# A change to a kernel

A Trainium2 kernel in raw Bass. Each change is traced through the code before it is run; then its result is given, and at the end why.

## The inputs

From the reference program:

~~~python
D_MODEL = 1024
BATCH = 1
SEQ = 1024
DEPTH = 1
DEC_BATCH = 8
DEC_SEQ = 8
PAST_LEN = 4096
PAGE_SIZE = 128
HEAD_DIM = 64
MIX_WIDTH = D_MODEL
RWKV_WIDTH = MIX_WIDTH // 2
ATTN_WIDTH = MIX_WIDTH - RWKV_WIDTH
RWKV_HEADS = RWKV_WIDTH // HEAD_DIM
ATTN_HEADS = ATTN_WIDTH // HEAD_DIM
DECAY_LORA = 32
AAA_LORA = 32
GATE_LORA = 96
RWKV_PROJ = 3 * RWKV_WIDTH + DECAY_LORA + AAA_LORA + GATE_LORA
IN_PROJ = RWKV_PROJ + 3 * ATTN_WIDTH
DILATED = ((128, 1), (512, 4), (2048, 16))
WIN_MAX = 2048
ROPE_THETA = 10000.0
N_GROUPS = 4
EXPERTS_PER_GROUP = 8
N_EXPERTS = N_GROUPS * EXPERTS_PER_GROUP
TOP_K_INNER = 2
EXPERT_FF = 256
PLE_DIM = 256
RMS_EPS = 1e-6
LNX_EPS = 1e-5 * HEAD_DIM
NEG_INF = -1e30
kernel_name = 'hymba_rwkv7_dilated_hmoe_step'
~~~

The reference program's inputs, by name, type and shape:

~~~text
x_prompt: float32 [1, 1024, 1024]
x_sample: float32 [8, 8, 1024]
cache_k_win: float32 [1, 8, 2048, 8, 64]
cache_v_win: float32 [1, 8, 2048, 8, 64]
state_wkv: float32 [1, 8, 8, 64, 64]
state_shift: float32 [1, 8, 1696]
p_prompt: float32 [1, 1, 1024, 256]
p_sample: float32 [1, 8, 8, 256]
norm_mix: float32 [1, 1024]
w_in: float32 [1, 1024, 3232]
mu_shift: float32 [1, 1696]
decay_w0: float32 [1, 512]
decay_w2: float32 [1, 32, 512]
iclr_a0: float32 [1, 512]
iclr_a2: float32 [1, 32, 512]
gate_g2: float32 [1, 96, 512]
k_k: float32 [1, 512]
k_a: float32 [1, 512]
r_k: float32 [1, 8, 64]
lnx_w: float32 [1, 512]
lnx_b: float32 [1, 512]
attn_out_norm: float32 [1, 512]
w_out: float32 [1, 1024, 1024]
norm_ffn: float32 [1, 1024]
router_group_w: float32 [1, 1024, 4]
router_group_b: float32 [1, 4]
router_expert_w: float32 [1, 1024, 32]
router_expert_b: float32 [1, 32]
expert_w_gate: float32 [1, 32, 1024, 256]
expert_w_up: float32 [1, 32, 1024, 256]
expert_w_down: float32 [1, 32, 256, 1024]
norm_ple: float32 [1, 1024]
ple_gate_w: float32 [1, 1024, 1024]
ple_proj: float32 [1, 256, 1024]
norm_final: float32 [1024]
~~~

## The kernel

This version passes the check below. Parts that the changes do not touch are left out, as marked.

~~~python
import numpy as np
import concourse.bass as bass
from concourse import mybir
from contextlib import ExitStack
D = 1024
KD = D // 128
S = 1024
NB, NT = 8, 8
TS = NB * NT
T = S + TS
CW = 64
NC = S // CW
NCH = NC + 1
H, E = 8, 64
RW = H * E
J = H // 2
LORA = 160
RP = 3 * RW + LORA
IP = RP + 3 * RW
TT = 9
CHUNKS = [(0, 352), (352, 352), (704, 384)]
# ... lines 22 to 52 left out
def raw_out(act, bank, n, raw, rows=128):
# ... lines 54 to 60 left out
def inputs(nc, g):
    with ExitStack() as ctx:
        sb = lambda n, s: ctx.enter_context(nc.sbuf_tensor(n, s, f32))
        sem = g.sems["inputs"].__getitem__
        bank = g.bank
# ... lines 66 to 70 left out
        edge, ends = g.edges[:, 3 * J:3 * J + 2, :], g.ends[:, 3 * J:3 * J + 2, :]
        rows = (128, 32)
        x_in = [sem(f"x{i}") for i in range(6)]
        squared, summed, meaned, rooted, normed, w_in, done, evac, tail, tail_evac, first, mixed, mixed_b, params = (
            sem(n) for n in NAMES["inputs"][6:])
        with nc.Block() as block:
# ... lines 77 to 100 left out
            def _(act):
                def squares(n, ks):
# ... lines 103 to 172 left out
            def _(dve):
# ... lines 174 to 212 left out
                samples(0).then_inc(mixed, 1)
# ... lines 214 to 218 left out
def rwkv(nc, g):
    with ExitStack() as ctx:
        sb = lambda n, s: ctx.enter_context(nc.sbuf_tensor(n, s, f32))
# ... lines 222 to 238 left out
        st, w0t = sb("st", [128, 2, E]), sb("w0t", [128, E])
# ... lines 240 to 243 left out
        bank = g.bank
# ... lines 245 to 250 left out
        sn = flat(wt[:, :, :])[:, 0:NB * E].rearrange("p (b e) -> p b e", b=NB)
        yT, cen, squares = kk, flat(xb[:, :, :]), tmp
# ... lines 253 to 262 left out
        PER = {"z": 10, "x": 10, "t": 8}
# ... lines 264 to 266 left out
        turned_piece = lambda n: (SUBS[n][0], min(SUBS[n][1], NC - SUBS[n][0]))
# ... lines 268 to 275 left out
        at = {z: x for x, z in enumerate(SLOTS)}
        hs = lambda hh: slice(64 * hh, 64 * hh + 64)
        qs = lambda hh, c: hs(hh if c % 2 == 0 else 1 - hh)
# ... lines 279 to 284 stand in the diff
        def jobs(j):
# ... lines 286 to 304 left out
        s = g.sems["rwkv"] | g.sems["early"]
# ... lines 306 to 311 left out
        with nc.Block() as block:
            @block.sync
            def _(sp):
# ... lines 315 to 329 left out
                load_wg(0)
# ... lines 331 to 348 stand in the diff
                        next_w3("r", jn)
# ... lines 350 to 352 left out
                    if jn == J - 1:
                        for q in "rkv":
                            sp.wait_ge(s[q + "_mm"], 3 * J)
# ... lines 356 to 365 stand in the diff
            @block.tensor
            def _(pe):
# ... lines 368 to 372 left out
                def spread(of, out, part):
                    for tt in range(4 * part, min(4 * part + 4, TT)):
                        n = rows_of(tt)
                        for h in range(2):
                            mm = pe.matmul(out[E * h:E * h + E, 128 * (tt % 4):128 * (tt % 4) + n],
# ... lines 378 to 385 left out
                def job(j, q, n, rows=range(KD)):
# ... lines 387 to 391 left out
                    if rows[0] == 0 and i >= 3:
                        qb, nb, pb = todo[i - 3]
                        if pb is None:
                            pe.wait_ge(s["t_ev"], nb + 1)
                        else:
                            pe.wait_ge(s[qb + "_ev"], 3 * pb + nb + 1)
                    elif rows[0] == 0 and j == J:
                        pe.wait_ge(s["t_ev"], 6)
# ... lines 400 to 410 left out
                def attention_part(h):
# ... lines 412 to 416 left out
                    if h == 0:
                        pe.wait_ge(g.qkv_in, 16)
                        pe.wait_ge(s["b_xev"], PER["x"] * J)
                        pe.wait_ge(s["b_tev"], PER["t"] * J)
                    if kd == 0 and at_ >= 3:
                        qb, nb, pb = todo[at_ - 3]
                        if pb is None:
                            pe.wait_ge(s["t_ev"], 3 * (qb == "h") + nb + 1)
# ... lines 425 to 427 left out
                    if kd == KD - 1:
                        mm.then_inc(s["t_mm"], 1)
                def slot(j, x):
# ... lines 431 to 470 left out
                    elif z[0] == "bonus":
                        a, w = CHUNKS[z[1]]
                        pe.wait_ge(s["a_rkr"], j + 1)
                        mm = pe.matmul(out[:, 0:w], g.headones[:, :], tmp[:, a:a + w], start=True, stop=True)
                    elif z[0] == "gm":
                        pe.wait_ge(s["a_bk"], j + 1)
# ... lines 477 to 485 left out
                    elif z[0] == "v":
                        pe.wait_ge(s["a_v"], j + 1)
# ... lines 488 to 515 left out
                def between(j):
                    jn, jp = after(j), before(j)
                    ahead, behind = jn is not None, jp is not None
# ... lines 519 to 526 left out
                    if 0 <= j < J:
                        pe.wait_ge(s["b_xev"], PER["x"] * (j + 1))
                        pe.wait_ge(s["b_tev"], PER["t"] * (j + 1))
                        pe.wait_ge(s["v_ev"], 3 * j + 3)
                    if ahead and j <= 0:
# ... lines 532 to 534 left out
                    for n in range(3):
                        if ahead and n:
# ... lines 537 to 555 stand in the diff
                        for part in range(3):
                            spread(stat, bank[NORM_SPREAD[part]], part).then_inc(s["d_bc"], 1)
                    for n in range(6):
                        if ahead:
                            job(j, "r", n // 2, halves[n % 2])
                        if behind and n == 1:
# ... lines 562 to 564 left out
                        if ahead and n == 1:
                            pe.wait_ge(s["a_sq"], jn + 1)
                            if behind:
                                pe.wait_ge(s["d_bcx"], 3 * jp + 1)
                            head_sums(tmp, bank[7]).then_inc(s["a_ss"], 1)
                        if ahead and n == 3:
                            pe.wait_ge(s["a_rec"], jn + 1)
                            if behind:
                                pe.wait_ge(s["d_bcx"], 3 * jp + 3)
                            for part in range(3):
                                spread(kstat, bank[KEY_SPREAD[part]], part).then_inc(s["a_nb"], 1)
# ... lines 576 to 580 left out
                def products_am(j):
                    pe.wait_ge(s["a_k"], j + 1)
# ... lines 583 to 595 left out
                def inverse_part(j, h):
# ... lines 597 to 600 left out
                    elif kind == "z":
                        pe.wait_ge(s["b_tev"], PER["t"] * j + 2 * (lv - 1) + sub + 1)
                    elif kind == "x":
                        if lv == 0:
                            pe.wait_ge(s["b_initx"], 2 * j + sub + 1)
                        pe.wait_ge(s["b_zev"], PER["z"] * j + 2 * lv + sub + 1)
                    else:
                        pe.wait_ge(s["b_xev"], PER["x"] * j + 2 * lv + sub + 1)
# ... lines 609 to 624 left out
                def step_u(j, c):
# ... lines 626 to 628 left out
                    if c < NC:
                        pe.wait_ge(s["c_sev"], (NC + 1) * j + c + 1)
# ... lines 631 to 635 left out
                    mm.then_inc(s["c_u"], 1)
# ... lines 637 to 639 left out
                    if c == 8:
                        pe.wait_ge(s["c_yev"], 2 * j + 1)
                    if c == NC:
                        pe.wait_ge(s["c_sev"], (NC + 1) * (j + 1))
                    for hh in range(2):
                        if c < NC:
                            pe.matmul(yout(c, hh), st[hs(hh), c % 2, :], query[hs(hh), c, :], start=True, stop=False)
                        else:
                            pe.matmul(yout(c, hh), g.ident[hs(hh), hs(hh)], w0s[hs(hh), 1, :, :], start=True, stop=False)
                def step_state(j, c):
                    pe.wait_ge(s["c_uev"], NCH * j + c + 1)
                    pe.wait_ge(s["c_uev1"], NCH * j + c + 1)
                    if c < NC:
                        for hh in range(2):
                            mm = pe.matmul(bank[2][hs(hh), SC], bkt[:, c, hh, :], uv[:, c, hh, :], start=False, stop=True)
                        mm.then_inc(s["c_s"], 1)
# ... lines 656 to 661 stand in the diff
                    def parts(n):
                        for h in todo[:n]:
# ... lines 664 to 675 left out
                    pe.wait_ge(s["a_query"], jp + 1)
# ... lines 677 to 679 left out
                    for c in range(NCH):
                        step_u(jp, c)
                        parts(1)
                        if j < J - 1 and c == 14:
                            pe.wait_ge(s["b_xev"], PER["x"] * (j + 1))
                            pe.wait_ge(s["b_tev"], PER["t"] * (j + 1))
# ... lines 686 to 698 left out
                        if j == J and c < 7:
                            attention_part(3 * KD + 2 * c + 1)
# ... lines 701 to 706 stand in the diff
                        mm = pe.matmul(bank[3][hs(hh), :], bkt[:, NC, hh, :], uvm[:, hh, :, :], start=True, stop=True)
                    mm.then_inc(s["c_s"], 1)
                pe.wait_ge(s["ready"], 1)
# ... lines 710 to 714 left out
            def _(act):
                def shift_out(j, q, n, b):
                    a, w = CHUNKS[n]
# ... lines 718 to 726 left out
                def attention_out(m):
                    i, n = m // 3, m % 3
                    a, w = CHUNKS[n]
                    act.wait_ge(s["t_mm"], m + 1)
                    act.activation((g.qr, g.kr)[i][:, a:a + w], bank[job_bank(J - 1, "qh"[i], n)][:, 0:w], ACT.Copy).then_inc(s["t_ev"], 1)
                def between(j):
                    jn, jp = after(j), before(j)
                    ahead, behind, own = jn is not None, jp is not None, 0 <= j < J
# ... lines 735 to 742 left out
                    def side(z):
# ... lines 744 to 746 left out
                        if z[0] == "start":
                            end = act.activation(w0s[:, :, :, :].rearrange("p a b t -> p b a t"),
                                                 b[:, 0:128].rearrange("p (b a t) -> p b a t", b=NB, a=2), ACT.Copy)
                        elif z[0] == "turn":
                            end = act.activation(w0t[:, :], b[:, 0:E], ACT.Copy)
                        elif z[0] in ("bk", "v"):
                            c0, c1 = 4 * z[1], min(4 * z[1] + 4, NCH)
                            if z[0] == "bk":
                                end = act.activation(bkt[:, c0:c1, :, :].rearrange("p c h e -> p (c h e)"), b[:, 0:128 * (c1 - c0)], ACT.Copy)
                            else:
                                for i in range(min(2, c1 - c0)):
                                    to = uv[64:128, c0 + i:c1:2, :, :].rearrange("p c h e -> p c (h e)")
                                    end = act.activation(to, b[64 * i:64 * i + 64, 0:128 * to.shape[1]].rearrange("p (c x) -> p c x", x=128), ACT.Copy)
# ... lines 760 to 766 stand in the diff
                        act.wait_ge(s["a_ar1"], j + 1)
                        act.activation(query[:, :, :], ar[:, :, 1, :], ACT.Copy).then_inc(s["a_query"], 1)
                    if ahead:
# ... lines 770 to 772 left out
                    if ahead and jn:
                        act.wait_ge(s["a_v"], jn)
                        act.wait_ge(s["a_rkr"], jn)
                        out("k", 0)
                    if ahead:
# ... lines 778 to 781 left out
                    if j == J - 1:
                        act.wait_ge(s["a_rkr"], J)
# ... lines 784 to 794 stand in the diff
                    if ahead and not jn:
# ... lines 796 to 798 left out
                    if ahead:
                        act.wait_ge(s["a_cum"], jn + 1)
                        act.activation(gain_before[:, :], cumb[:, :], ACT.Exp, scale=-LOGC)
                        out("k", 1)
                    if behind:
                        act.wait_ge(s["d_eps"], jp + 1)
                        act.activation(stat[:, :], stat[:, :], ACT.Sqrt).then_inc(s["d_root"], 1)
# ... lines 806 to 808 left out
                    if ahead:
# ... lines 810 to 812 left out
                        act.activation(gain[:, :], cum[:, :], ACT.Exp, scale=-LOGC).then_inc(s["a_exp"], 1)
                        act.wait_ge(s["a_kk"], jn + 1)
                        act.activation(tmp[:, :], kk[:, :], ACT.Square).then_inc(s["a_sq"], 1)
# ... lines 816 to 822 left out
                    if ahead:
                        act.wait_ge(s["a_max"], jn + 1)
                        act.activation(kstat[:, :], kstat[:, :], ACT.Sqrt).then_inc(s["a_root"], 1)
# ... lines 826 to 857 left out
                def steps(j):
                    for c in range(NCH):
                        act.wait_ge(s["c_u"], NCH * j + c + 1)
# ... lines 861 to 877 left out
            def _(dve):
# ... lines 879 to 890 left out
                        dve.tensor_copy(g.ends[:, J * KIND[q] + j, :], raw[:, S::NT + 1]).then_inc(s["ends"], 1)
# ... lines 892 to 902 left out
                    dve.tensor_tensor(cumb[:, :], cum[:, :], lw[:, :], ALU.subtract).then_inc(s["a_cum"], 1)
# ... lines 904 to 914 left out
                def between(j):
                    jn, jp = after(j), before(j)
                    ahead, behind, own = jn is not None, jp is not None, 0 <= j < J
# ... lines 918 to 960 left out
                        dve.tensor_scalar(stat[0:64, 16:18], bank[3][0:64, 16:18], 1.0 / E, LNX_EPS, ALU.mult, ALU.add).then_inc(s["d_eps"], 1)
# ... lines 962 to 971 left out
                    if behind:
                        for n, (a, w) in enumerate(SPANS):
                            dve.wait_ge(s["d_bc"], 3 * jp + n + 1)
                            dve.scalar_tensor_tensor(out=cen[:, a:a + w], in0=cen[:, a:a + w], scalar=param("lnx_w", jp),
                                                     in1=bank[NORM_SPREAD[n]][:, 0:w], op0=ALU.mult, op1=ALU.mult).then_inc(s["d_bcx"], 1)
# ... lines 977 to 980 left out
                    if behind:
                        dve.drain()
                        for n, (a, w) in enumerate(CHUNKS):
                            dve.wait_ge(s["g_mm"], 3 * jp + n + 1)
                            dve.tensor_tensor(cen[:, a:a + w], cen[:, a:a + w], bank[job_bank(j, "g", n)][:, 0:w], ALU.mult).then_inc(s["g_ev"], 1)
                    if ahead:
                        dve.wait_ge(s["a_ss"], jn + 1)
                        dve.tensor_scalar(kstat[:, 0:16], bank[7][:, 0:16], 1e-24, None, ALU.max)
                        dve.tensor_scalar(kstat[0:64, 16:18], bank[7][0:64, 16:18], 1e-24, None, ALU.max).then_inc(s["a_max"], 1)
# ... lines 990 to 992 left out
                    if ahead:
                        dve.wait_ge(s["a_root"], jn + 1)
                        dve.reciprocal(kstat[:, :], kstat[:, :]).then_inc(s["a_rec"], 1)
                    if own:
                        pairs(3)
                    if ahead:
                        for n, (a, w) in enumerate(SPANS):
                            dve.wait_ge(s["a_nb"], 3 * jn + n + 1)
                            dve.tensor_tensor(kk[:, a:a + w], kk[:, a:a + w], bank[KEY_SPREAD[n]][:, 0:w], ALU.mult).then_inc(s["a_nbx"], 1)
# ... lines 1002 to 1010 left out
                    if ahead:
                        if own:
                            wait_made(dve, j, at[("v", 4)])
                            dve.wait_ge(s["a_query"], j + 1)
                        dve.drain()
                        dve.wait_ge(s["a_exp"], jn + 1)
                        dve.scalar_tensor_tensor(out=ar[:, :, 0, :], in0=c3(kk[:, :]), scalar=-1.0, in1=c3(gain_before[:, :]), op0=ALU.mult, op1=ALU.mult)
                        dve.tensor_tensor(bk[:, :, 0, :], c3(tmp[:, :]), c3(gain_inv[:, :]), ALU.mult).then_inc(s["a_k"], 1)
                        dve.tensor_tensor(bk[:, :, 1, :], c3(k[:, :]), c3(gain_inv[:, :]), ALU.mult).then_inc(s["a_bk"], 1)
# ... lines 1020 to 1022 left out
                        dve.tensor_tensor(ar[:, :, 1, :], c3(r[:, :]), c3(gain[:, :]), ALU.mult).then_inc(s["a_ar1"], 1)
                        dve.scalar_tensor_tensor(out=tmp[:, :], in0=r[:, :], scalar=param("r_k", jn), in1=k[:, :], op0=ALU.mult, op1=ALU.mult).then_inc(s["a_rkr"], 1)
                        shift_in(jn, "v", 0)
                        shift_in(jn, "v", 1)
                def first_parts(j):
                    cs = lambda sub: slice(8 * sub, 8 * sub + 8)
                    x = xa[j % 2]
                    for sub in range(2):
# ... lines 1031 to 1033 left out
                        dve.tensor_tensor(x[:, cs(sub), :], b3(bank[MB[sub]], 8), br(g.m_level[:, 0, :], 8), ALU.mult)
                        dve.tensor_tensor(alow[:, cs(sub), :], b3(bank[EB[sub]], 8), br(g.m_low[:, 0, :], 8), ALU.mult)
# ... lines 1036 to 1042 stand in the diff
                    for sub in range(2):
                        dve.tensor_tensor(xb[:, cs(sub), :], xb[:, cs(sub), :], br(g.m_eye[:, :], 8), ALU.add).then_inc(s["b_initx"], 1)
                def inverse_out(j, h):
                    sub, lv, kind = h % 2, level(h), kind_of(h)
                    ev, od = b3(bank[EB[sub]], 4), b3(bank[OB[sub]], 4)
                    dve.wait_ge(s["b_" + kind], PER[kind] * j + 2 * lv + sub + 1)
# ... lines 1049 to 1060 left out
                def inverse_and_steps(j):
                    jp = before(j)
                    todo = list(range(PARTS)) if j < J else []
                    def parts(n):
                        for h in todo[:n]:
                            inverse_out(j, h)
# ... lines 1067 to 1073 stand in the diff
                        shift_in(j, "v", 2).then_inc(s["a_v"], 1)
                    if jp is None:
                        parts(PARTS)
                        return
                    for c in range(NCH):
                        dve.wait_ge(s["c_u"], NCH * jp + c + 1)
                        dve.tensor_copy(uv[0:64, c, 1, :], bank[1][0:64, 0:E]).then_inc(s["c_uev1"], 1)
                        parts(1)
                        if c < NC:
                            dve.wait_ge(s["c_s"], (NC + 1) * jp + c + 1)
                            dve.tensor_scalar(st[:, (c + 1) % 2, :], bank[2][:, SC], chunk_gain[:, jp % 2, c:c + 1], None, ALU.mult).then_inc(s["c_sev"], 1)
                        parts(1)
                    dve.drain()
                    dve.wait_ge(s["c_uev"], NCH * (jp + 1))
                    dve.wait_ge(s["c_y"], NCH * (jp + 1))
# ... lines 1089 to 1091 left out
                    last.then_inc(s["c_um"], 1)
                    dve.wait_ge(s["c_s"], (NC + 1) * (jp + 1))
                    dve.tensor_tensor(sn[:, :, :], bank[3][:, :].rearrange("p (b e) -> p b e", b=NB), s0[jp % 2][:, :, :], ALU.add)
                    dve.drain()
                    dve.tensor_tensor(sn[:, :, :], sn[:, :, :], seq_gain[:, jp % 2, :].unsqueeze(2).broadcast_to([128, NB, E]), ALU.mult).then_inc(s["d_in"], 1)
# ... lines 1097 to 1101 left out
                dve.memset(raw_r[:, 0:1], 0.0).then_inc(s["ready"], 1)
# ... lines 1103 to 1107 left out
SCALE = E ** -0.5
NSEL = 1280
KB = NSEL // 128
def attention(nc, g):
# ... lines 1112 to 1119 stand in the diff
        qr, kr = g.qr[:, 0:T], g.kr
        vt = sb("vt", [128, TT, 128])
# ... lines 1122 to 1133 left out
        s = g.sems["attention"]
# ... lines 1135 to 1137 left out
        TURNS = [(0, 4), (4, 4), (8, 3)]
# ... lines 1139 to 1152 left out
        for x, z in enumerate(slots):
# ... lines 1154 to 1158 left out
        def wait_slot_read(pe, j, x):
            pe.wait_ge(free[x % 2], uses(x % 2) * j + x // 2 + 1)
# ... lines 1161 to 1168 stand in the diff
                for j in range(J):
                    sp.wait_ge(s["q_done"], 2 * j + 2)
                    sp.dma_start(g.o_kT[128 * j:128 * j + 128, :], kr[:, :]).then_inc(s["q_outs"], 16)
                    sp.wait_ge(s["v_ev"], 3 * j + 3)
                    sp.dma_start(g.o_v[0:S, :].rearrange("(t p) c -> p t c", p=128)[:, :, 128 * j:128 * j + 128], vt[:, 0:8, :]).then_inc(s["q_outs"], 16)
                    sp.dma_start(g.o_v[S:T, 128 * j:128 * j + 128], vt[0:64, 8, :]).then_inc(s["q_outs"], 16)
                    sp.wait_ge(s["d_scored"], j + 1)
                    sp.dma_start(g.cache[:, :], g.d_vcj[j]).then_inc(s["vc_in"], 16)
                    if j + 1 < J:
                        sp.wait_ge(s["v_mm"], 3 * j + 3)
                        sp.dma_start(w3[:, :, :, :], g.d_wqkv[j + 1]).then_inc(s["q_w"], 16)
# ... lines 1180 to 1196 stand in the diff
                pool.drain()
                pool.memset(qd[:, :, :, :], 0.0).then_inc(s["zeroed"], 1)
                g.clear(pool, "feed_forward")
            @block.tensor
            def _(pe):
                def project(j):
                    if j:
                        pe.wait_ge(s["q_w"], 16 * j)
                    else:
                        pe.wait_ge(g.qkv_in, 16)
                    for i in range(2 if j else 0):
                        for n, (a, w) in enumerate(CHUNKS):
                            if i and n:
                                pe.wait_ge(free[n - 1], uses(n - 1) * j)
                            for k in range(KD):
# ... lines 1212 to 1218 stand in the diff
                                if j:
                                    pe.wait_ge(s["q_ev"], 6 * (j - 1) + 3 * n + c + 1)
                                pe.matmul(bank[QK[n][c]][:, 0:w], rot[:, :], (qr, kr)[n][:, a:a + w], start=True, stop=True).then_inc(s["q_rot"], 1)
# ... lines 1222 to 1401 left out
            def _(dve):
# ... lines 1403 to 1463 left out
                def decode_pick(j):
# ... lines 1465 to 1467 left out
                    dve.wait_ge(s["d_valued"], j + 1)
# ... lines 1469 to 1479 stand in the diff
                    for i in range(8):
# ... lines 1481 to 1500 left out
G, EPG, NE, FF = 4, 8, 32, 256
# ... lines 1502 to 1506 left out
NW, NX = 4, 3
# ... lines 1508 to 1510 left out
TURNS = [(e,) for e in range(SINGLES - 4 * len(PAIRED))]
# ... lines 1512 to 1514 left out
IN_TURN = [e for places in TURNS for e in places]
load_of = {e: n for n, e in enumerate(IN_TURN)}
turn_of = lambda e: next(u for u, places in enumerate(TURNS) if e in places)
# ... lines 1518 to 1520 left out
WSIZE = 2 * KD * FF + 2 * D
def rows_of(t):
    return min(128, T - 128 * t)
def split_weights(x):
    gate, up, down = x[:, 0:KD * FF], x[:, KD * FF:2 * KD * FF], x[:, 2 * KD * FF:WSIZE]
# ... lines 1526 to 1539 left out
def feed_forward(nc, g):
    with ExitStack() as ctx:
        sb = lambda n, s, d=f32: ctx.enter_context(nc.sbuf_tensor(n, s, d))
        bank = g.bank
# ... lines 1544 to 1584 left out
        s = g.sems["feed_forward"]
        kept, w_in, wd_in, xg_in = ([s[f"{n}{i}"] for i in range(m)] for n, m in (("kept", 3), ("w", NW), ("wd", NW), ("x", NX)))
        LOADS = ((gain, g.d_ffn_gain), (wr, g.d_wr), (br, g.d_br), (upper, g.d_upper), (iota, g.d_iota),
                 (w4, g.d_w4), (w32, g.d_w32), (fixed, g.d_fixed), (i32t, g.d_i32t), (valid, g.d_valid), (tokv, g.d_tokv), (pad_a, g.d_pad_a))
        with nc.Block() as block:
            @block.sync
            def _(sp):
                for dst, src in LOADS:
                    if dst is i32t:
                        sp.wait_ge(s["summed"], 1)
                    sp.dma_start(dst, src).then_inc(s["consts"], 16)
# ... lines 1596 to 1598 left out
                for t in range(TT):
                    sp.wait_ge(s["xnorm"], t + 1)
                    sp.dma_start(g.xn[128 * t:128 * t + 128, :], xn[:, t % 3, :]).then_inc(kept[t % 3], 16)
# ... lines 1602 to 1608 left out
                for u in range(turn_of(IN_TURN[NE - NW - 1]) + 2):
                    for m in (load_of[e] + NW for e in TURNS[u]):
                        if m < NE:
                            which = sp.value_load(order[0:1, IN_TURN[m]:IN_TURN[m] + 1], min_val=0, max_val=NE - 1)
                            sp.wait_ge(s["up"], u + 1)
                            load_chosen_up(sp, g, weights[m % NW], which, w_in[m % NW])
                    for m in (load_of[e] + NW for e in TURNS[u - 1] if u):
                        if m < NE:
# ... lines 1617 to 1624 stand in the diff
                pool.memset(g.h[64:128, TT - 1, :], 0.0).then_inc(s["zeroed"], 1)
                for i in range(3):
                    pool.wait_ge(kept[i], 16 * len(range(i, TT, 3)))
                pool.wait_ge(s["idx"], 1)
                for u, places in enumerate(TURNS):
                    if u == next(n for n, places in enumerate(TURNS) if max(places) >= NW):
# ... lines 1631 to 1633 left out
                    for i, e in enumerate(places):
# ... lines 1635 to 1638 left out
            def _(pe):
                def project(t):
                    r = rows_of(t)
                    for part, rows in ((0, g.rwT), (1, g.attT)):
# ... lines 1643 to 1651 left out
                        for i in range(2):
                            if t:
                                pe.wait_ge(s["evicted"], 4 * (t - 1) + 2 * part + i + 1)
                            for k in range(J):
                                if t == 0 and i == 0:
                                    if part == 0:
                                        if k == 0:
                                            pe.wait_ge(g.rw_in, 32)
                                        pe.wait_ge(g.wo_in[k], 16)
                                    else:
                                        pe.wait_ge(s["gained"], k + 1)
                                mm = pe.matmul(bank[2 * part + i][:, :], rows[:, k, 128 * t:128 * t + 128], wo[:, J * part + k, 512 * i:512 * i + 512],
                                               start=(k == 0), stop=(k == J - 1))
# ... lines 1665 to 1714 left out
                def up(u):
# ... lines 1716 to 1739 left out
                def down(u):
# ... lines 1741 to 2056 left out
def later_passes(nc, g):
    with ExitStack() as ctx:
        sb = lambda n, s, d=f32: ctx.enter_context(nc.sbuf_tensor(n, s, d))
        bank = g.bank
# ... lines 2061 to 2183 left out
def finish(nc, g):
    with ExitStack() as ctx:
        sb = lambda n, s: ctx.enter_context(nc.sbuf_tensor(n, s, f32))
        sem = g.sems["finish"].__getitem__
        bank = g.bank
# ... lines 2189 to 2318 left out
CACHE_POSITIONS = [x for x in range(1536) if x % 16 < 8] + list(range(1536, 2048))
def masks():
# ... lines 2321 to 2336 left out
    rot = np.zeros((128, 128))
# ... lines 2338 to 2342 left out
    count = log_count(np.arange(128)[:, None] + (S - 128) - np.arange(S)[None, :])
    r = np.arange(128)
    mcache = log_count(2048 + (r % NT)[:, None] - np.array(CACHE_POSITIONS)[None, :])
    token = NT * (r // 16) + r % NT
    own = np.arange(TS)[None, :]
    mnew = np.where(token[:, None] // NT == own // NT, log_count(token[:, None] % NT - own % NT), -8e30)
# ... lines 2349 to 2356 left out
    return dict(routing, mcache=f(mcache), mnew=f(mnew), own_tok=f(token[:, None] == own), own_half=f(own_half), cos=f(np.cos(ang)), sin=f(np.sin(ang)), rot=f(rot), count=f(count), m_low=f(low), m_level=f(level), m_pair=f(pair), m_seq=f(mseq), m_eye=f(two(s == t)),
                keep=f(np.broadcast_to(keep, (128, T))), ones=f(np.ones((128, 128))), headones=f(p // E == q // E), ident=f(p == q),
                center=f((p == q) - (p // E == q // E) / E), headsel=f(p // E == np.arange(2)[None, :]))
def lay_out(i):
# ... lines 2361 to 2383 left out
    return dict(masks(), kcj=kcj, wqkv=wqkv, wrkv=wrkv, x=x, wout=c(a["w_out"][0]), ffn_gain=over(a["norm_ffn"][0]), final_gain=over(a["norm_final"]),
# ... lines 2385 to 2388 left out
                edges=c(edges), stT=c(a["state_wkv"][0].transpose(1, 3, 0, 2).reshape(RW, NB * E)))
OUTS = dict(ends=(128, 3 * J + 2, 1 + NB), pwkv=(RW, E), swkv=(RW, NB * E), kT=(RW, T), v=(T, RW), y=(T, D))
NAMES = dict(
# ... lines 2392 to 2402 stand in the diff
    feed_forward="summed meaned rooted gained projected evicted added zeroed squared f_meaned f_rooted consts xnorm turned evac logits lev "
                 "p_in shifted exped counted ranked placed found idx ordered p_done p_out "
                 "x_turned xev up silu gated h_turned h down yev stored0 stored1 kept0 kept1 kept2 w0 w1 w2 w3 wd0 wd1 wd2 wd3 x0 x1 x2",
    later_passes="tok_in zero_in scat idx_in x_in turned xev up silu h down yev stored w0 w1 rows combined y0 y1",
    finish="gain_in combined squared meaned rooted normed turned evac gates sigd updated y_squared y_meaned y_rooted y_ready outs y0 y1 y2 y3")
NAMES = {stage: names.split() for stage, names in NAMES.items()}
class Parts:
    def __init__(self):
        self.sems, self.held = {}, {}
    def take(self, nc, stage):
        self.held[stage] = ExitStack()
        self.sems[stage] = {n: self.held[stage].enter_context(nc.semaphore(f"{stage}_{n}")) for n in NAMES[stage]}
# ... lines 2415 to 2417 left out
    def clear(self, pool, *stages):
        for stage in stages:
            for semaphore in self.sems[stage].values():
                pool.sem_clear(semaphore)
def build(nc, g):
    with ExitStack() as ctx:
        sb = lambda n, s, d=f32: ctx.enter_context(nc.sbuf_tensor(n, s, d))
        g.bank = [ctx.enter_context(nc.psum_tensor(f"bank{i}", [128, 512], f32)) for i in range(8)]
        for stage in ("early", "kept", "inputs", "rwkv"):
# ... lines 2427 to 2432 stand in the diff
            def _(pool):
# ... lines 2434 to 2437 left out
        g.xn = nc.dram_tensor("xn_rows", (TT * 128, D), f32, kind="Internal").ap()
        g.rw = nc.dram_tensor("rw_rows", (RW, T), f32, kind="Internal").ap()
        g.yb = nc.dram_tensor("y_rows", (sum(CAPS), D), f32, kind="Internal").ap()
        g.yb2 = nc.dram_tensor("y_rows_later", (NE * CAP, D), f32, kind="Internal").ap()
        g.h = sb("h", [128, TT, D])
        g.ss = sb("ss", [128, TT])
        with ExitStack() as mix:
            sm = lambda n, s, d=f32: mix.enter_context(nc.sbuf_tensor(n, s, d))
# ... lines 2446 to 2451 stand in the diff
                g.constants = [(g.ident[:, :], g.d_ident)]
                g.headones, g.center, g.headsel = se("headones", [128, 128]), se("center", [128, 128]), se("headsel", [128, 2])
                g.m_low, g.m_level, g.m_pair = se("m_low", [128, 2, CW]), se("m_level", [128, 7, CW]), se("m_pair", [128, 2, 128])
                g.m_seq, g.m_eye, g.keep = se("m_seq", [128, NB]), se("m_eye", [128, CW]), se("keep", [128, T])
                g.constants += [(g.headones[:, :], g.d_headones), (g.center[:, :], g.d_center), (g.headsel[:, :], g.d_headsel), (g.m_low[:, :, :], g.d_m_low), (g.m_level[:, :, :], g.d_m_level),
                                (g.m_pair[:, :, :], g.d_m_pair), (g.m_seq[:, :], g.d_m_seq), (g.m_eye[:, :], g.d_m_eye), (g.keep[:, :], g.d_keep)]
                g.ends, g.edges = se("ends", [128, 3 * J + 2, 1 + NB]), se("edges", [128, 3 * J + 2, NB])
# ... lines 2459 to 2487 left out
def kernel(**inputs):
# ... lines 2489 to 2499 left out
    ends = np.asarray(r["out_ends"]).transpose(1, 0, 2).reshape(-1, 1 + NB)[:RP]
# ... lines 2501 to 2508 left out
~~~

## The check

Each version is built for the chip and then run in the instruction-level simulator with its race detector on. The run must end, and the outputs must be finite and agree with the reference within bounds. A version can fail by a data race, a semaphore race, a deadlock, NaN or inf, wrong values, a read of memory that it has not written, or a refusal by the build. The simulator fills memory that was never written with NaN and refuses most reads of bytes that still belong to an earlier tile.

## Change 1, to the kernel above

~~~diff
--- before.py
+++ after.py
@@ -279,6 +279,7 @@
         both = lambda x: x.rearrange("p a t -> p (a t)")
         SC = slice(448, 512)
         CENTER, NORM_SPREAD, KEY_SPREAD = (7, 2, 3), (7, 2, 3), (2, 3, 7)
+        center_bank = lambda j, n: bank[(7, 1, 0)[n] if j == J - 1 else CENTER[n]]
         param = lambda name, j: g.prm[:, PC[name] + j:PC[name] + j + 1]
         before = lambda j: j - 1 if j >= 1 else None
         after = lambda j: j + 1 if j + 1 < J else None
@@ -331,18 +332,26 @@
                 load_wg(1)
                 for j in range(-1, J + 1):
                     jn, jp = after(j), before(j)
+                    if j == J:
+                        sp.wait_ge(s["a_rkr"], J)
+                        sp.wait_ge(s["b_xev"], PER["x"] * J)
+                        sp.wait_ge(s["b_tev"], PER["t"] * J)
+                        sp.dma_start(g.cos, g.d_cos).then_inc(g.turn_in, 16)
+                        sp.dma_start(g.sin, g.d_sin).then_inc(g.turn_in, 16)
+                        sp.wait_ge(s["c_sev"], (NC + 1) * (J - 1) + NB + 4)
+                        sp.dma_start(g.rot, g.d_rot).then_inc(g.turn_in, 16)
                     if jp is not None:
                         sp.wait_ge(s["c_sev"], (NC + 1) * (jp + 1))
-                        sp.dma_start(g.o_pwkv[128 * jp:128 * jp + 128, :], st[:, NC % 2, :]).then_inc(s["c_outs"], 16)
+                        sp.dma_start(g.o_pwkv[128 * jp:128 * jp + 128, :], st[:, NC % 2, :]).then_inc(g.c_outs, 16)
                         sp.wait_ge(s["d_in"], jp + 1)
-                        sp.dma_start(g.o_swkv[128 * jp:128 * jp + 128, :], sn[:, :, :].rearrange("p b v -> p (b v)")).then_inc(s["c_outs"], 16)
+                        sp.dma_start(g.o_swkv[128 * jp:128 * jp + 128, :], sn[:, :, :].rearrange("p b v -> p (b v)")).then_inc(g.c_outs, 16)
                         if jp + 2 < J:
                             load_s0(jp + 2)
                     if jn is not None:
                         next_w3("k", jn)
                     if jp is not None:
                         sp.wait_ge(s["g_ev"], 3 * jp + 3)
-                        sp.dma_start(g.rw[128 * jp:128 * jp + 128, :], cen).then_inc(s["rw_out"], 16)
+                        sp.dma_start(g.rw[128 * jp:128 * jp + 128, :], cen).then_inc(g.rw_out, 16)
                         if jp + 2 < J:
                             load_wg(jp + 2)
                     if jn is not None:
@@ -356,10 +365,7 @@
                         sp.dma_start(g.w3[:, :], g.d_wqkv[0].rearrange("p k i c -> p (k i c)")).then_inc(g.qkv_in, 16)
                     if jn == J - 1:
                         sp.wait_ge(s["ends"], 3 * J)
-                        sp.dma_start(g.o_ends, g.ends[:, :, :]).then_inc(s["out_ends"], 16)
-                sp.wait_ge(s["out_ends"], 16)
-                sp.wait_ge(s["c_outs"], 32 * J)
-                sp.wait_ge(s["rw_out"], 16 * J)
+                        sp.dma_start(g.o_ends, g.ends[:, :, :]).then_inc(g.out_ends, 16)
             @block.gpsimd
             def _(pool):
                 g.clear(pool, "attention")
@@ -537,19 +543,15 @@
                             job(j, "w", n)
                             job(j, "a", n)
                         group(n)
-                    if behind:
-                        pe.wait_ge(s["c_yev"], 2 * (jp + 1))
-                        pe.wait_ge(s["c_last"], jp + 1)
-                        for n, (a, w) in enumerate(CHUNKS):
-                            if n == 2:
-                                pe.wait_ge(s["d_in"], jp + 1)
-                            pe.matmul(bank[CENTER[n]][:, 0:w], g.center[:, :], yT[:, a:a + w], start=True, stop=True).then_inc(s["d_mean"], 1)
+                    if behind and ahead or j == J - 1:
+                        centers(jp)
                     for n in range(6):
                         if ahead and j >= 0 and n >= 2:
                             job(j, "k", n // 2, halves[n % 2])
                         group(3 + n)
                         if behind and n == 3:
                             pe.wait_ge(s["d_sq"], 3 * jp + 3)
+                            pe.wait_ge(s["d_in"], jp + 1)
                             head_sums(squares, bank[3]).then_inc(s["d_var"], 1)
                     if behind:
                         pe.wait_ge(s["d_rec"], jp + 1)
@@ -656,6 +658,14 @@
                     for hh in range(2):
                         mm = pe.matmul(yout(c, hh), uv[:, c, hh, :], gm[:, c, hh, CW:128], start=False, stop=True)
                     mm.then_inc(s["c_y"], 1)
+                def centers(jp):
+                    for n, (a, w) in enumerate(CHUNKS):
+                        pe.wait_ge(s["c_yev"], 2 * jp + min(n + 1, 2))
+                        if n == 2:
+                            pe.wait_ge(s["c_last"], jp + 1)
+                            if jp < J - 1:
+                                pe.wait_ge(s["d_in"], jp + 1)
+                        pe.matmul(center_bank(jp, n)[:, 0:w], g.center[:, :], yT[:, a:a + w], start=True, stop=True).then_inc(s["d_mean"], 1)
                 def inverse_and_steps(j):
                     jp = before(j)
                     todo = list(range(PARTS)) if j < J else []
@@ -701,6 +711,8 @@
                     if j == J - 1:
                         attention_part(6)
                         attention_part(7)
+                    if j == J:
+                        centers(jp)
                     pe.wait_ge(s["c_um"], jp + 1)
                     pe.wait_ge(s["c_yev"], 2 * (jp + 1))
                     for hh in range(2):
@@ -760,7 +772,7 @@
                         else:
                             c0, m = SUBS[z[1]] if z[0] == "bv" else turned_piece(z[1])
                             if z == ("turned", 0) and behind:
-                                act.wait_ge(s["c_outs"], 32 * (jp + 1))
+                                act.wait_ge(g.c_outs, 32 * (jp + 1))
                             end = act.activation((bv if z[0] == "bv" else wt)[:, c0:c0 + m, :], b[:, 0:m * CW].rearrange("p (c x) -> p c x", c=m), ACT.Copy)
                         end.then_inc(free[x % 2], 1)
                     if own:
@@ -784,11 +796,11 @@
                         attention_out(0)
                     if behind:
                         if jp:
-                            act.wait_ge(s["rw_out"], 16 * jp)
+                            act.wait_ge(g.rw_out, 16 * jp)
                         for n, (a, w) in enumerate(CHUNKS):
                             act.wait_ge(s["d_mean"], 3 * jp + n + 1)
-                            act.activation(squares[:, a:a + w], bank[CENTER[n]][:, 0:w], ACT.Square)
-                            act.activation(cen[:, a:a + w], bank[CENTER[n]][:, 0:w], ACT.Copy).then_inc(s["d_sq"], 1)
+                            act.activation(squares[:, a:a + w], center_bank(jp, n)[:, 0:w], ACT.Square)
+                            act.activation(cen[:, a:a + w], center_bank(jp, n)[:, 0:w], ACT.Copy).then_inc(s["d_sq"], 1)
                     if own:
                         side(("bk", 0))
                         side(("v", 0))
@@ -1036,7 +1048,7 @@
                         dve.drain()
                         dve.tensor_tensor(x[:, cs(sub), :], x[:, cs(sub), :], br(g.m_eye[:, :], 8), ALU.add)
                         if sub == 0 and j >= 2:
-                            dve.wait_ge(s["rw_out"], 16 * (j - 1))
+                            dve.wait_ge(g.rw_out, 16 * (j - 1))
                         dve.tensor_tensor(xb[:, evens(sub), :], b3(bank[EB[sub]], 8)[:, 0:8:2, :], br(g.m_level[:, 5, :], 4), ALU.mult)
                         dve.tensor_tensor(xb[:, odds(sub), :], b3(bank[OB[sub]], 4), br(g.m_level[:, 5, :], 4), ALU.mult).then_inc(s["b_init"], 1)
                     dve.drain()
@@ -1067,7 +1079,7 @@
                         del todo[:n]
                     if jp is not None:
                         if jp:
-                            dve.wait_ge(s["c_outs"], 32 * jp)
+                            dve.wait_ge(g.c_outs, 32 * jp)
                         dve.memset(st[:, 0, :], 0.0).then_inc(s["c_sev"], 1)
                     if j < J:
                         first_parts(j)
@@ -1112,8 +1124,8 @@
     with ExitStack() as ctx:
         sb = lambda n, s: ctx.enter_context(nc.sbuf_tensor(n, s, f32))
         bank = g.bank
-        cos, sin = sb("cos", [128, T]), sb("sin", [128, T])
-        rot, count = sb("rot", [128, 128]), sb("count", [128, S])
+        cos, sin, rot = g.cos, g.sin, g.rot
+        count = sb("count", [128, S])
         mcache, mnew = sb("mcache", [128, NSEL]), sb("mnew", [128, TS])
         own_tok, own_half = sb("own_tok", [128, TS]), sb("own_half", [128, 2, 128])
         w3 = g.w3[:, :].rearrange("p (k i c) -> p k i c", i=3, k=KD)
@@ -1161,8 +1173,7 @@
         with nc.Block() as block:
             @block.sync
             def _(sp):
-                for dst, src in ((cos, g.d_cos), (sin, g.d_sin), (rot, g.d_rot), (count, g.d_count), (mcache, g.d_mcache),
-                                 (mnew, g.d_mnew), (own_tok, g.d_own_tok)):
+                for dst, src in ((count, g.d_count), (mcache, g.d_mcache), (mnew, g.d_mnew), (own_tok, g.d_own_tok)):
                     sp.dma_start(dst[:, :], src).then_inc(s["tables"], 16)
                 sp.dma_start(own_half[:, :, :], g.d_own_half).then_inc(s["tables"], 16)
                 sp.dma_start(g.cache[:, :], g.d_kcj[0]).then_inc(s["k_in"], 16)
@@ -1180,17 +1191,18 @@
                         sp.wait_ge(s["d_valued"], j + 1)
                         sp.dma_start(g.cache[:, :], g.d_kcj[j + 1]).then_inc(s["k_in"], 16)
                 sp.wait_ge(s["v_mm"], 3 * J)
-                sp.dma_start(g.rwT[:, 3:J, :], g.rw.rearrange("(j p) t -> p j t", p=128)[:, 3:J, :]).then_inc(g.rw_in, 16)
                 sp.dma_start(g.h[:, 0:8, :], g.d_x[0:S, :].rearrange("(t p) d -> p t d", p=128)).then_inc(g.x_in, 16)
                 sp.dma_start(g.h[0:TS, 8, :], g.d_x[S:T, :]).then_inc(g.x_in, 16)
                 sp.wait_ge(s["s_qk"], 8 * J)
                 sp.wait_ge(s["d_scored"], J)
                 sp.wait_ge(s["q_outs"], 48 * J)
-                sp.dma_start(g.rwT[:, 0:3, :], g.rw.rearrange("(j p) t -> p j t", p=128)[:, 0:3, :]).then_inc(g.rw_in, 16)
+                sp.wait_ge(g.rw_out, 16 * J)
+                sp.dma_start(g.rwT[:, :, :], g.rw.rearrange("(j p) t -> p j t", p=128)).then_inc(g.rw_in, 16)
                 sp.wait_ge(s["d_valued"], J)
                 for k in range(KD):
                     sp.dma_start(g.wo[:, k, :], g.d_wout[128 * k:128 * k + 128, :]).then_inc(g.wo_in[k], 16)
-                sp.wait_ge(s["q_outs"], 48 * J)
+                sp.wait_ge(g.c_outs, 32 * J)
+                sp.wait_ge(g.out_ends, 16)
             @block.gpsimd
             def _(pool):
                 pool.memset(vt[64:128, TT - 1, :], 0.0)
@@ -1212,7 +1224,7 @@
                                 mm = pe.matmul(bank[QK[i][n]][:, 0:w], w3[:, k, i, :], g.uT[:, k, a:a + w], start=(k == 0), stop=(k == KD - 1))
                             mm.then_inc(s["q_mm"], 1)
                     if j == 0:
-                        pe.wait_ge(s["tables"], 128)
+                        pe.wait_ge(g.turn_in, 48)
                     for n, (t0, m) in enumerate(VJ):
                         if n < 2:
                             for c, (a, w) in enumerate(CHUNKS):
@@ -1469,11 +1481,13 @@
                     dve.scalar_tensor_tensor(out=picked[:, :, :], in0=bank[2][:, 0:256].rearrange("p (a c) -> p a c", a=2), scalar=drtotal[:, 0:1],
                                              in1=own_half[:, :, :], op0=ALU.mult, op1=ALU.mult).then_inc(s["d_pick"], 1)
                 dve.wait_ge(s["zeroed"], 1)
-                dve.wait_ge(s["tables"], 128)
+                dve.wait_ge(g.turn_in, 48)
                 for j in range(J):
                     if j >= 2:
                         add_squares(j - 1)
                     rotate(j)
+                    if j == 0:
+                        dve.wait_ge(s["tables"], 80)
                     soften(j, 0)
                     soften(j, 1)
                     decode_soften(j)
@@ -1617,8 +1631,10 @@
                             which = sp.value_load(order[0:1, IN_TURN[m]:IN_TURN[m] + 1], min_val=0, max_val=NE - 1)
                             sp.wait_ge(s["down"], u)
                             load_chosen_down(sp, g, weights[m % NW], which, wd_in[m % NW])
-                sp.wait_ge(s["down"], turn_of(IN_TURN[NE - 3]) + 1)
+                sp.wait_ge(s["down"], turn_of(IN_TURN[NE - 4]) + 1)
                 for k in range(KD):
+                    if k == WSIZE // D:
+                        sp.wait_ge(s["up"], turn_of(IN_TURN[NE - 3]) + 1)
                     sp.dma_start(g.wp[:, k, :], g.d_pgate[128 * k:128 * k + 128, :]).then_inc(g.wp_in[k], 16)
             @block.gpsimd
             def _(pool):
@@ -2392,11 +2408,11 @@
     early="s_const k_mm w3_r w3_k w3_v wwa_in0 edges",
     inputs="x0 x1 x2 x3 x4 x5 squared summed meaned rooted normed w_in done evac tail tail_evac first mixed mixed_b params",
     rwkv="wwa_in1 wg_in0 wg_in1 s0_in0 s0_in1 v_mm r_mm w_mm a_mm g_mm k_ev v_ev r_ev w_ev a_ev g_ev "
-                 "ends out_ends a_cum a_kk a_sq a_ss a_max a_root a_rec a_nb a_nbx a_exp a_k a_bk a_v a_rkr a_ar1 a_query "
+                 "ends a_cum a_kk a_sq a_ss a_max a_root a_rec a_nb a_nbx a_exp a_k a_bk a_v a_rkr a_ar1 a_query "
                  "b_am b_init b_initx b_slot b_free0 b_free1 b_z b_zev b_x b_xev b_t b_tev "
-                 "c_u c_uev c_uev1 c_s c_sev c_y c_yev c_last c_um c_outs "
-                 "d_in d_mean d_sq d_var d_eps d_root d_rec d_bc d_bcx rw_out ready t_mm t_ev",
-    kept="qkv_in mixed_in rw_in wo0 wo1 wo2 wo3 wo4 wo5 wo6 wo7 wp0 wp1 wp2 wp3 wp4 wp5 wp6 wp7",
+                 "c_u c_uev c_uev1 c_s c_sev c_y c_yev c_last c_um "
+                 "d_in d_mean d_sq d_var d_eps d_root d_rec d_bc d_bcx ready t_mm t_ev",
+    kept="qkv_in mixed_in rw_in turn_in c_outs rw_out out_ends wo0 wo1 wo2 wo3 wo4 wo5 wo6 wo7 wp0 wp1 wp2 wp3 wp4 wp5 wp6 wp7",
     attention="tables q_w q_mm q_ev q_rot q_done qd_done v_mm v_ev q_outs k_in vc_in zeroed "
                  "s_qk s_neg s_exp s_rt s_slot s_free0 s_free1 s_pv s_oev sq_done "
                  "d_scored d_read d_raised d_exped d_valued d_pick",
@@ -2427,6 +2443,7 @@
             g.take(nc, stage)
         g.s_const = g.sems["early"]["s_const"]
         g.qkv_in, g.x_in, g.rw_in = (g.sems["kept"][n] for n in ("qkv_in", "mixed_in", "rw_in"))
+        g.turn_in, g.c_outs, g.rw_out, g.out_ends = (g.sems["kept"][n] for n in ("turn_in", "c_outs", "rw_out", "out_ends"))
         g.wo_in, g.wp_in = ([g.sems["kept"][f"{n}{k}"] for k in range(KD)] for n in ("wo", "wp"))
         with nc.Block() as block:
             @block.gpsimd
@@ -2446,6 +2463,8 @@
             g.w3 = sm("w3", [128, 3 * KD * 128])
             g.mixed = sm("mixed", [128, (2 * J + 1) * T])
             g.qr, g.kr = g.mixed[:, 0:T + 1 + NB], g.mixed[:, T + 1 + NB:2 * T + 1 + NB]
+            g.cos, g.sin = g.mixed[:, 3 * T:4 * T], g.mixed[:, 7 * T:8 * T]
+            g.rot = g.mixed[:, 2 * T + 1 + NB + NB * E:2 * T + 1 + NB + NB * E + 128]
             with ExitStack() as early:
                 se = lambda n, s, d=f32: early.enter_context(nc.sbuf_tensor(n, s, d))
                 g.uT = g.h[:, :, :].rearrange("p t d -> p (t d)")[:, 0:KD * T].rearrange("p (k t) -> p k t", k=KD)
~~~

### Trace

1. Hunks in order.
- `center_bank` gives (7, 1, 0) for pair J-1 and (7, 2, 3) otherwise.
- At j == J, SP loads cos, sin and rot into slices of `g.mixed`, on `turn_in`. `c_outs`, `rw_out` and `out_ends` become kept semaphores. Three closing SP waits of `rwkv` go.
- PE `centers` is factored out and runs early for the last pair. Head sums gain a `d_in` wait. ACT reads through `center_bank`.
- Attention drops its cos, sin and rot tensors. `tables` has five loads. The rwT load becomes one DMA, and `c_outs` and `out_ends` are waited at SP's end there.
- PE and DVE wait `turn_in` 48, and DVE waits `tables` 80 after `rotate(0)`.
- `feed_forward` loads `wp` after different waits.
- Names and views are declared to match.

2. Counts. `tables` covers count, mcache, mnew, own_tok and own_half, 5 × 16 = 80. `turn_in` gets three loads, 48, and is only waited at the full value, so no partial count of several DMAs can satisfy it. `c_outs` gets 32 per pair, 128 in all. `rw_out` gets 64 and `out_ends` 16. These closing values are reachable.

3. Places of cos, sin and rot. T = 1088, so cos is columns 3264 to 4351, sin 7616 to 8703, and rot 2185 + 512 = 2697 to 2824. `qr` ends at 1097 and `kr` at 2185, so neither meets rot. `mixed` has 9T = 9792 columns, so nothing runs out of bounds. The rwkv occupants of these columns are in lines left out. The waits preceding the loads are `a_rkr` 4, `b_xev` 40, `b_tev` 32, and for rot `c_sev` = 17·3 + 12 = 63. DVE reaches 63 by the memset plus eleven state updates of pair 3, so the wait is satisfiable before 68.

4. Does the rwT load destroy cos early? It now follows `v_mm` 12, `s_qk` 32, `d_scored` 4 and `q_outs` 192. The kT output behind `q_outs` waits `q_done` 2j+2, so the last rotation has finished with cos and rot before the load. The old separate load of slab 3 after `v_mm` is gone. The attT placement relative to sin is not printed.

5. PE `centers(3)`: can it deadlock? It needs `c_yev` 7 for n = 0, 8 for n = 1 and 2, then `c_last` 4. It follows all 17 steps, before the wait on `c_um`. DVE's `c_um` path needs `c_uev` and `c_y`, both from steps already issued. The final `c_s` comes later on PE, and the printed DVE wait for it follows `c_um`. The ACT lines that raise `c_last` are left out; no printed line makes them depend on that final `c_s`. No cycle is visible.

6. Its banks. Bank 1 held u at `bank[1][0:64, 0:E]`; `step_state` waits `c_uev` and `c_uev1` at NCH·j + c + 1, which for c = 16 covers every read. For bank 7, DVE reads the norm spread of pair J-2 in `between(J-1)`, before its later `c_uev1` increments, and PE has waited on those. For bank 0, which held the other head's u, the same `c_uev` wait covers every read. For pairs below J-1, n = 2 still waits `d_in` before bank 3. In the last pair bank 3 is written by `head_sums`, now after `d_in` J. Reads of columns 0 to 351 need only the first 512 columns of yT, so `c_yev` 7 suffices.

7. `wp`. WSIZE = 4096 + 2048 = 6144, so k = 0 to 5 fill one weight slot and k = 6, 7 enter the first 2048 columns of the next, its gate part. Expert positions 28 and 29 use slots 0 and 1. The first six rows wait for down of position 28, and the last two for up of position 29. `down` never reads the gate part; the existing up loads use the same kind of `up` wait. This closes, given the slots lie end to end.

8. Removed waits. SP formerly ended rwkv with `out_ends` 16, `c_outs` 32·J and `rw_out` 16·J. Which reads did they close? For pair 3: `st[:, NC % 2, :]`, `sn` (the first 512 columns of `wt`), and `cen` (`xb`). Earlier `g.ends` is also read. The ACT wait at `("turned", 0)` and the DVE wait `32 * jp` cover only up to 96 of `c_outs`; the DVE wait `16 * (j - 1)` on `rw_out` covers up to 32, and the ACT wait in `between(J)` 48. The printed lines never wait for the last pair inside rwkv.

9. Is the source memory reused before the waits that replaced them? `st` comes from `ctx.enter_context(nc.sbuf_tensor(...))` in rwkv, so it is deallocated when rwkv leaves its context. `ends` comes from the `early` stack; its closing line relative to attention is not printed. Attention then allocates count (1024 floats), mcache (1280), mnew, own_tok, own_half and vt. The early constants from headones to edges sum to about 2490 floats. With `early` closed and count allocated straight after it, count and mcache alone would cover 2304 of them and the next tables the remainder, and vt and later tensors would run on into rwkv's former space.

10. What orders the new writes? Attention's SP begins with `sp.dma_start(dst[:, :], src)` into count and mcache with no wait. Pool begins with `memset(vt[64:128, TT - 1, :])`, also without one. `rw_out` 64 is waited just before rwT, and `c_outs` 128 and `out_ends` 16 at SP's very end. Could SP's queue order cover it? The Trainium skill's DMA page says two DMAs on one queue are not ordered and completion is not FIFO per issuing engine; only the completion semaphore orders them. An engine barrier at a block's end does not count these SP DMAs as landed either. So the out-DMAs may still read freed bytes while attention writes its tensors. Exact addresses are not printed, and a layout that keeps st, wt, xb and ends clear of attention would escape.

11. DRAM `g.rw`: the write is closed by `sp.wait_ge(g.rw_out, 16 * J)` before the rwT read. The outputs themselves are complete by the end of attention.

12. Weighing. Counts, PE order, the last centers' banks and `wp` hold on the printed lines. The open place is the deferred completion of the output DMAs from `ends`, `st` and `cen`, whose source tensors leave scope while attention loads tables and clears vt with no wait. The forecast is a data race between one of these DMA reads and a first attention write, with doubt left because the address map is unseen.

Verdict before the run: it fails with a data race (chance of passing: 42 in 100).

### Result

The version deadlocked.

~~~text
DeadlockException: Deadlock detected!
simulate(): machine quiescent with 19 timeline(s) still parked — deadlock:
  core 0 I-10937: parked on SemWait { wait: SyncWait { sync_type: semaphore, id: 148, ant_name: Some("feed_forward_xnorm"), wait_mode: sem_ge_imm, wait_value: Some(1), wait_reg: None }, receive_overhead_ns: 0 }
  core 0 I-11850: parked on SemWait { wait: SyncWait { sync_type: semaphore, id: 207, ant_name: Some("feed_forward_kept0"), wait_mode: sem_ge_imm, wait_value: Some(48), wait_reg: None }, receive_overhead_ns: 8 }
  core 0 I-12024: parked on SemWait { wait: SyncWait { sync_type: semaphore, id: 109, ant_name: Some("kept_rw_in"), wait_mode: sem_ge_imm, wait_value: Some(32), wait_reg: None }, receive_overhead_ns: 12 }
  core 0 I-13907: parked on SemWait { wait: SyncWait { sync_type: semaphore, id: 251, ant_name: Some("feed_forward_added"), wait_mode: sem_ge_imm, wait_value: Some(1), wait_reg: None }, receive_overhead_ns: 8 }
[cut]
~~~

## Trying a fix

The printed part of the message parks one timeline on `kept_rw_in` for 32, others on `feed_forward_xnorm` 1, `feed_forward_kept0` 48 and `feed_forward_added` 1; the rest of the 19 are cut. `g.rw_in` is `kept_rw_in`. Before the change two rwT loads raised it by 16 each, one for slab 3 and one for slabs 0 to 2. The change merged them into one DMA with one `then_inc(g.rw_in, 16)`, but `project(0)` on PE still has `pe.wait_ge(g.rw_in, 32)`. The count stops at 16, so PE issues no projection; `added`, `xnorm` and then `kept0` likely starve behind it. The repair must make the wait equal the one load's 16. Lowering it keeps the merged DMA, which writes all of `g.rwT`. No other printed line waits on `g.rw_in`; `turn_in` 48 and `tables` 80 match their loads.

~~~diff
--- before.py
+++ after.py
@@ -1673,5 +1673,5 @@
                                     if part == 0:
                                         if k == 0:
-                                            pe.wait_ge(g.rw_in, 32)
+                                            pe.wait_ge(g.rw_in, 16)
                                         pe.wait_ge(g.wo_in[k], 16)
                                     else:
~~~

One DMA gives exactly 16, so the wait passes only once the whole of rwT has landed, and the projection can start. The run already reached `feed_forward`, which speaks against a deadlock in the earlier stages. What remains is what the deadlock hid: the new `wp` waits and their weight slots, or a left-out use of `g.rw_in`. The `wp` arithmetic closes on the printed lines, so a pass is likely. Chance of passing: 87 in 100.

The patched version passed the check.

The run confirms that 16 is the count the wait can reach and that the later stages, the new `wp` waits included, pass the check; the patched version was not run on a chip. The patch cures the fault and gives up nothing of the change. Giving the load an increment of 32 would also fit the old wait by count (not run), so the try's "must" is too strict. That `added`, `xnorm` and `kept0` starve behind PE is, as the try says, likely, since it rests on left-out lines.

## Why change 1 failed

The deciding rule is arithmetic in the code: a wait above the sum of all increments never passes. Before the change the two rwT loads together supplied exactly what `project` waits for, and that wait stands in `feed_forward`, which the change edits only at the `wp` loads. A chip would hang too (not run); the Trainium skill's page on debugging hangs lists unsatisfiable semaphore waits among the usual causes.

The trace in hindsight. Step 4 had the decisive fact, that "The old separate load of slab 3" is gone, but used it only to ask about overwriting cos. Step 2 counted `tables`, `turn_in`, `c_outs`, `rw_out` and `out_ends` and never set `rw_in` against its consumer. Step 12's claim that the counts "hold on the printed lines" was therefore false. Step 11 stopped at the wait before the DMA and did not follow the semaphore that the DMA raises. The printed `pe.wait_ge(g.rw_in, 32)` set against one remaining `.then_inc(g.rw_in, 16)` shows the hang on every schedule.

Steps 9, 10 and 12 put a data race first: late output DMAs reading freed `st`, `cen` or `ends`. The patched version keeps those deferred waits unchanged, and the race detector reported nothing. That pass does not settle the chip. Step 10's sentence that a block-end barrier does not count these SP DMAs as landed rested on no printed line, and no address overlap had been shown.

To carry over. When a change merges, splits or removes DMAs that increment a semaphore, add up its remaining increments and compare the total with every wait on it, including waits in stages the diff does not touch.
